# A change to a kernel

A Trainium2 kernel in raw Bass. Each change is traced through the code before it is run; then its result is given, and at the end why.

## The inputs

From the reference program:

~~~python
D_MODEL = 1024
BATCH = 1
SEQ = 512
DEPTH = 1
HEAD_DIM = 64
ROPE_DIM = HEAD_DIM // 4
ROPE_THETA = 500000.0
NORM_EPS = 1e-6
D_FF = 2816
NSA_HEADS = 8
NSA_KV_GROUPS = 2
NSA_HPG = NSA_HEADS // NSA_KV_GROUPS
CMP_BLOCK = 32
CMP_STRIDE = 16
CMP_HIDDEN = 2 * HEAD_DIM
SLC_BLOCK = 64
SLC_TOPN = 16
WIN = 512
Q_BLOCK = 128
FORCE = 1e9
DIL_PAIRS = ((128, 1), (512, 4), (2048, 16))
DIL_GROUPS = len(DIL_PAIRS)
DIL_HEADS = 4
DIL_BLOCK = 128
NSA_Q = NSA_HEADS * HEAD_DIM
NSA_KV = NSA_KV_GROUPS * HEAD_DIM
DIL_W = DIL_HEADS * HEAD_DIM
IN_SIZES = (NSA_Q, 6 * NSA_KV, 3 * NSA_HEADS, 3 * DIL_GROUPS * DIL_W, 2 * D_MODEL)
N_IN = sum(IN_SIZES)
NEG = -1e30
kernel_name = "hybrid_nsa_dilated_macaron_block"
_drawn_inputs = setup_inputs
def setup_inputs(seed: int = 0) -> dict:
    key = jax.random.key(seed)
    ks = jax.random.split(key, 20)
    f32 = jnp.float32
    def w(k, shape, fan_in):
        return jax.random.normal(k, shape, f32) * fan_in ** -0.5
    def gain(k, shape):
        return 1.0 + 0.02 * jax.random.normal(k, shape, f32)
    x = jax.random.normal(ks[0], (BATCH, SEQ, D_MODEL), f32)
    offset = jax.random.randint(ks[1], (BATCH, 1), 0, 4096, dtype=jnp.int32)
    positions = (offset + jnp.arange(SEQ, dtype=jnp.int32)[None, :]).astype(jnp.int32)
    return {
        "x": x,
        "positions": positions,
        "norm_ffn1": gain(ks[2], (DEPTH, D_MODEL)),
        "ffn1_w_in": w(ks[3], (DEPTH, D_MODEL, 2 * D_FF), D_MODEL),
        "ffn1_w_out": w(ks[4], (DEPTH, D_FF, D_MODEL), D_FF),
        "norm_mix": gain(ks[5], (DEPTH, D_MODEL)),
        "w_in": w(ks[6], (DEPTH, D_MODEL, N_IN), D_MODEL),
        "cmp_pos": 0.02 * jax.random.normal(ks[7], (DEPTH, 2, CMP_BLOCK, HEAD_DIM), f32),
        "cmp_w1": w(ks[8], (DEPTH, 2, CMP_BLOCK * HEAD_DIM, CMP_HIDDEN), CMP_BLOCK * HEAD_DIM),
        "cmp_w2": w(ks[9], (DEPTH, 2, CMP_HIDDEN, HEAD_DIM), CMP_HIDDEN),
        "w_branch_nsa": w(ks[10], (DEPTH, NSA_Q, D_MODEL), NSA_Q),
        "w_branch_dil": w(ks[11], (DEPTH, DIL_W, D_MODEL), DIL_W),
        "w_out": w(ks[12], (DEPTH, D_MODEL, D_MODEL), D_MODEL),
        "norm_ffn2": gain(ks[13], (DEPTH, D_MODEL)),
        "ffn2_w_in": w(ks[14], (DEPTH, D_MODEL, 2 * D_FF), D_MODEL),
        "ffn2_w_out": w(ks[15], (DEPTH, D_FF, D_MODEL), D_FF),
        "norm_final": gain(ks[16], (D_MODEL,)),
    }
def setup_inputs(seed=0):
    import zlib
    import numpy as np
    out = dict(_drawn_inputs(seed))
    spreads = {}
    factors = {'norm_ffn1': 6.455,
     'norm_mix': 8.0,
     'cmp_pos': 37.616,
     'norm_ffn2': 18.692,
     'norm_final': 8.163}
    for name, (base, spread) in spreads.items():
        noise = np.random.default_rng([zlib.crc32(name.encode()), seed]).standard_normal(out[name].shape)
        drawn = base * np.exp(spread * noise) if base else spread * noise
        out[name] = __import__('jax').numpy.asarray(drawn.astype(out[name].dtype))
    for name, factor in factors.items():
        out[name] = (out[name] * factor).astype(out[name].dtype)
    return out
~~~

## The kernel

This version passes the check below. Parts that the changes do not touch are left out, as marked.

~~~python
from contextlib import ExitStack
import numpy as np
import concourse.bass as bass
from concourse import mybir
ALU = mybir.AluOpType
ACT = mybir.ActivationFunctionType
AX = mybir.AxisListType
F32 = mybir.dt.float32
F32R = mybir.dt.float32r
BF16 = mybir.dt.bfloat16
I32 = mybir.dt.int32
P = 128
T = 512
D = 1024
FF = 2816
TT = T // P
KD = D // P
# ... lines 18 to 29 left out
EPS = 1e-6
# ... lines 31 to 45 left out
VCOL = 2 * P + NG
# ... lines 47 to 60 left out
    for at in (BANDCOL - NEAR, FARCOL):
# ... lines 62 to 71 left out
def build(nc, x, positions, norm_ffn1, ffn1_w_in, ffn1_w_out, norm_mix, w_in, cmp_pos, cmp_w1, cmp_w2,
# ... lines 73 to 75 left out
    with outer:
        def sem(name):
            return outer.enter_context(nc.semaphore(name))
        edge = [16512]
        def at(name, shape, offset, dt=F32):
            return nc.alloc_sbuf_tensor_at(name, shape, dt, offset=offset)
# ... lines 82 to 91 left out
        x_sums = small("x_sums", [P, 2, TT])
# ... lines 93 to 95 left out
        ROW = 18944
        RAW = ROW + 7 * 2048
# ... lines 98 to 100 left out
        def block_at(i, part=0):
            return MAIN + i * BLOCK + part * 4096
# ... lines 103 to 106 left out
        tmp_b = at("tmp_b", [P, T], ROW + 4 * 2048)
        square = at("square", [P, 2, T], ROW + 5 * 2048)
# ... lines 109 to 111 left out
        w_hi = at("w_hi", [P, 2, KD * VCOL], RAW + 2 * KD * VCOL * 4, F32R)
        w_lo = at("w_lo", [P, 2, KD * VCOL], RAW + 2 * 2 * KD * VCOL * 4, F32R)
        xT = at("xT", [P, KD, T], block_at(0))
        xg_hi = at("xg_hi", [P, KD, T], block_at(2), F32R)
        xg_lo = at("xg_lo", [P, KD, T], block_at(4), F32R)
        xs = at("xs", [P, KD, T], block_at(10))
        x_nat = at("x_nat", [P, TT, D], block_at(8))
# ... lines 119 to 126 stand in the diff
        raws = [w_raw[:, 0, 0:SLOT], w_raw[:, 1, 0:SLOT]]
        raws += [at(f"raw_{r}", [P, SLOT], block_at(12 + r))[:, :] for r in (2, 3, 4)]
        squared = at("squared", [P, KD, T], block_at(0))
        y = at("y", [P, 6, T], block_at(6))
        edge[0] = block_at(6) + 6 * T * 4
# ... lines 132 to 152 left out
        gains = vec_cols[:, 0:32].rearrange("p (n m) -> p n m", n=4)
        pos_t = vec_cols[:, 32:64].rearrange("p (v j) -> p v j", v=2)
        ident = const[:, 0:P]
        ones = const[:, P:2 * P]
# ... lines 157 to 162 left out
        ps = outer.enter_context(nc.psum_tensor("ps", [P, 8, T], F32))
# ... lines 164 to 191 left out
        U_GM, U_BR = {}, {}
# ... lines 193 to 197 left out
        for mm in range(KD // 2):
# ... lines 199 to 205 left out
        U_WO = []
        for mm in range(KD // 2):
# ... lines 208 to 211 left out
        BASE = (1, N_UNITS)
# ... lines 213 to 216 left out
        UNITS = 6
# ... lines 218 to 248 left out
        H1_BANKS, H2_BANKS = (0, 1, 4, 5), (2, 3, 6, 7)
# ... lines 250 to 272 left out
        x_squared = sem("x_after_ffn1_squared")
        pos_landed = sem("positions_landed")
        small_landed = sem("mixer_constants_landed")
# ... lines 276 to 283 stand in the diff
        var_ready = sem("variance_ready")
        std_ready = sem("std_ready")
        diag_ready = sem("rstd_diagonal_ready")
# ... lines 287 to 298 left out
        up_sems = {n: sem(f"up_{n}") for n in per_ffn}
        def up(i, name, value):
            return up_sems[name], value + i * per_ffn[name]
# ... lines 302 to 366 left out
        CH = [("t", U_CTOK, 0, "tok0"), ("t", U_CTOK, 1, "tok1"), ("t", U_K, 0, "ks"), ("t", U_K, 1, "kw")]
# ... lines 368 to 424 left out
        def filled(n):
            c, part = FILL.get(n, (0, (0, 0)))
# ... lines 427 to 493 left out
        def op_landed(eng, i, g, half):
# ... lines 495 to 500 left out
            elif kind == "D":
# ... lines 502 to 505 left out
                eng.wait_ge(raw_landed[r], value + i * RAW_COUNT[r])
            else:
                eng.wait_ge(*up(i, {1: "diff", 3: "t2_ready", 4: "t1_ready", 6: "t4_ready"}[o], n))
# ... lines 509 to 526 stand in the diff
                (at, k, c), src = piece[0], piece[1]
                p0 = piece[2] if len(piece) > 2 else 0
                rows = src.shape[0]
# ... lines 530 to 539 left out
        def load_x(eng, part, m0, m1, n):
            xv = x[0].rearrange("(t p) d -> p t d", p=P)
            for tt in range(0, TT, n):
                eng.dma_start(x_nat[:, tt:tt + n, m0 * P:m1 * P], xv[:, tt:tt + n, m0 * P:m1 * P]).then_inc(x_landed[part], 16)
# ... lines 544 to 562 left out
        def sync_up(sp, i, wi, wd):
            for kind, n, g in SEGMENTS[2:]:
# ... lines 565 to 586 left out
                else:
# ... lines 588 to 590 left out
                    sp.wait_ge(*up(i, "op_lo", 2 * (gd + 2)))
                    load_up(sp, i, n, B11, wi)
                    sp.wait_ge(*up(i, "op_lo", 2 * (gd + 3)))
# ... lines 594 to 601 stand in the diff
        def _(sp):
            load_first(sp, 0, ffn1_w_in)
            load_x(sp, 0, 0, 1, TT)
# ... lines 605 to 671 left out
        def pool_values_by_class(pl, c):
            _, _, tt, name = CH[c]
# ... lines 674 to 679 left out
        def _(pl):
# ... lines 681 to 698 left out
            pl.wait_ge(rope_done, len(ROPED))
            pl.dma_start(gain_row[:, :, :].rearrange("p a c -> p (a c)"),
                         norm_final.rearrange("(a d) -> a d", a=1).broadcast_to([P, D])).then_inc(gain_row_landed, 16)
        def act_split(act, j):
            s = j % 2
            if j >= N_UNITS:
                return
            act.wait_ge(landed[s], landed_at[j])
            if j >= 2:
                done, value = release(before_in_slot(j))
                act.wait_ge(done, value)
            else:
                act.wait_ge(*up(0, "down", 16 * 2 + 4 * (2 + j) + 4))
            w = width_of(j)
            nc.scalar.activation(w_hi[:, s, 0:w], w_raw[:, s, 0:w], ACT.Copy).then_inc(hi_ready, 1)
        def act_first_hi(act, m):
            act.wait_ge(xt_psum, m + 1)
            nc.scalar.activation(xg_hi[:, m, :], x_bank(m), ACT.Copy, scale=gains[:, 0, m:m + 1]).then_inc(g_hi, 1)
        def act_token_squares(act, tt):
            if tt:
                act.wait_ge(*up(0, "nat_squared", tt))
            for part, n in enumerate((1, 1, 2, TT)):
# ... lines 721 to 729 stand in the diff
            nc.scalar.activation(xs[:, m, :], xT[:, m, :], ACT.Copy,
                                 scale=gains[:, 2, m:m + 1]).then_inc(up_sems["xs_ready"], 1)
        def act_std(act, n):
            act.wait_ge(var_ready, n + 1)
            nc.scalar.activation(norm_s[:, 1, :], norm_s[:, 0, :], ACT.Sqrt).then_inc(std_ready, 1)
        def act_exp(act, n):
# ... lines 736 to 739 left out
            if it[0] == "cmp":
                nc.scalar.activation(probs[:, e, :], probs[:, e, :], ACT.Exp, scale=SCALE).then_inc(exp_ready, 1)
# ... lines 742 to 752 left out
            for i, at, w, m, total in parts:
                last = nc.scalar.activation(probs[:, e, i * T + at:i * T + at + w], ps[:, b + i, at:at + w], ACT.Exp,
                                            bias=stat[:, e, 1, m:m + 1], scale=-1.0,
                                            accum_out=stat[:, e, 2, total:total + 1])
# ... lines 757 to 806 left out
        def act_op_half(act, i, g, half):
# ... lines 808 to 810 left out
            part = op_part(g, half)
# ... lines 812 to 816 left out
        def act_chain(act, i, u, n, g):
# ... lines 818 to 824 left out
            elif u == 1:
                act.wait_ge(*up(i, "nat_squared", 8 if i else TT))
            nc.scalar.activation(lane(u, g, n), up_bank("y" if n == 1 else "x", g, u), ACT.Copy).then_inc(up_sems["chain_copied"], 1)
        def act_turned(act, i, u, half, g):
# ... lines 829 to 831 left out
            hi, _, bank = turned(u, half, g)
            nc.scalar.activation(hi, bank, ACT.Copy).then_inc(up_sems["p_hi"], 1)
        def act_silu22(act, i, u, g):
            act.wait_ge(*up(i, "c22", 2 * (u - 1) + g + 1))
            nc.scalar.activation(lane(u, g, 1), lane(u, g, 1), ACT.Silu,
                                 scale=rstd_col[:, 2 * g + 1:2 * g + 2]).then_inc(up_sems["silu22"], 1)
        def act_silu12(act, i, u, g):
            act.wait_ge(*up(i, "product", 14 * (u - 1) + 10 + g + 1))
            act.wait_ge(*up(i, "v11", 2 * (u - 1) + g + 1))
            nc.scalar.activation(lane(u, g, 0), up_bank("x", g, u), ACT.Silu,
                                 scale=rstd_col[:, 2 * g:2 * g + 1]).then_inc(up_sems["silu12"], 1)
        def act_sum(act, i, o):
            act.wait_ge(*up(i, "sum_ready", (S3, S1, S2, S4).index(o) + 1))
            if o == S4:
                act.wait_ge(*up(i, "plain", 1))
            elif o == S3 and i:
                act.wait_ge(wo_psum, KD)
# ... lines 849 to 855 stand in the diff
                act_op(act, i, 1)
                act_nat(act, i, 6)
# ... lines 858 to 860 left out
                nc.scalar.activation(warm[:, :], ones[:, 0:1], ACT.Silu)
            act_sum(act, i, S3)
# ... lines 863 to 871 left out
            for tt in range(TT):
                act.wait_ge(*up(i, "plain", 2 + tt))
                nc.scalar.activation(prod_lane(0, tt % 2, tt // 2), ps[:, tt, 256:512], ACT.Silu,
                                     scale=rstd_col[:, tt:tt + 1]).then_inc(up_sems["silu_plain"], 1)
# ... lines 876 to 911 left out
        def act_down(act, i, d, g0):
# ... lines 913 to 922 left out
            if i == 0 and d == 1:
                act.wait_ge(rope_args, 1)
                nc.scalar.activation(sin_t[:, :], sin_t[:, :], ACT.Sin, scale=0.5).then_inc(rope_sines, 1)
                nc.scalar.activation(cos_t[:, :], cos_t[:, :], ACT.Sin).then_inc(rope_sines, 1)
            if ends:
                nc.scalar.activation(warm[:, :], ones[:, 0:1], ACT.Sqrt)
            act_op(act, i, g0 + 3)
            if not ends:
# ... lines 931 to 945 stand in the diff
        def act_nat(act, i, m):
            act.wait_ge(*up(i, "nat_psum", m + 1))
            nc.scalar.activation(x_nat[:, :, m * P:m * P + P], ps[:, 6 + m % 2, :].rearrange("p (t c) -> p t c", c=P),
                                 ACT.Copy).then_inc(up_sems["nat_ready"], 1)
        def act_nat_squares(act, i, half):
            act.wait_ge(*up(i, "nat_ready", 4 * half + 4))
            for tt in range(TT):
                if half or tt:
                    act.wait_ge(*up(i, "nat_squared", 4 * half + tt))
                nc.scalar.activation(square[:, 0, :], x_nat[:, tt, half * T:half * T + T], ACT.Square,
                                     accum_out=x_sums[:, half, tt:tt + 1]).then_inc(up_sems["nat_squared"], 1)
# ... lines 957 to 967 left out
        def act_final(act):
            sums, var, std = last_stats[:, 0:8], last_stats[:, 8:12], last_stats[:, 12:16]
            for n, (tt, half) in enumerate(LAST_TILES):
                act.wait_ge(*up(1, "added", 16 + n + 1))
                nc.scalar.activation(squared[:, n, :], x_nat[:, tt, half * T:half * T + T], ACT.Square,
                                     accum_out=sums[:, 4 * half + tt:4 * half + tt + 1]).then_inc(fin_squares, 1)
                if half:
                    act.wait_ge(fin_var, tt + 1)
                    nc.scalar.activation(std[:, tt:tt + 1], var[:, tt:tt + 1], ACT.Sqrt).then_inc(fin_std, 1)
                    act.wait_ge(fin_rstd, tt + 1)
                    act.wait_ge(fin_gained, tt + 1)
                    nc.scalar.activation(normed[:, tt, 0:T], x_nat[:, tt, 0:T], ACT.Copy,
                                         scale=rstd_col[:, tt:tt + 1]).then_inc(fin_act, 1)
        @block.scalar
        def _(act):
# ... lines 983 to 987 left out
            nc.scalar.activation(w_hi[:, BASE[0] % 2, 0:T], raws[4][:, 0:T], ACT.Copy).then_inc(first_hi, 1)
            act.wait_ge(gains_ready, 1)
            for m in range(KD):
                act_first_hi(act, m)
                if m == 0:
                    act.wait_ge(pair_landed[0], 32)
                    nc.scalar.activation(w_hi[:, BASE[0] % 2, T:2 * T], raws[4][:, T:2 * T], ACT.Copy).then_inc(
# ... lines 995 to 1010 stand in the diff
                        act_split(act, CH[step[1]][1] + 2)
                elif step[0] == "gates":
# ... lines 1013 to 1025 left out
            for m in range(KD):
# ... lines 1027 to 1029 left out
                nc.scalar.activation(merged[m][0][:, :], gate_args(m)[0], ACT.Copy).then_inc(m_hi, 1)
# ... lines 1031 to 1045 left out
        V = nc.vector
        def dve_split(dve, j, half=None):
            s = j % 2
            if j >= N_UNITS:
                return
            w = width_of(j)
            c = slice(0, w) if half is None else slice(half * w // 2, (half + 1) * w // 2)
            dve.wait_ge(hi_ready, j + 1)
            lo = V.tensor_tensor(w_lo[:, s, c], w_raw[:, s, c], w_hi[:, s, c].bitcast(F32), ALU.subtract)
            if half != 0:
                lo.then_inc(lo_ready, 1)
        def dve_gained_lo(dve, n, m, x):
# ... lines 1058 to 1073 stand in the diff
            dve.wait_ge(std_ready, n + 1)
            link(dve, V.reciprocal(inv, std))
            link(dve, V.tensor_tensor(t, inv, inv, ALU.mult))
            link(dve, V.tensor_tensor(t, t, var, ALU.mult))
            link(dve, V.tensor_scalar(t, t, -0.5, 1.5, ALU.mult, ALU.add))
# ... lines 1079 to 1116 left out
        def dve_chunk(dve, c):
            kind, _, i, name = CH[c]
# ... lines 1119 to 1184 left out
        def dve_factor(dve, n):
# ... lines 1186 to 1201 left out
            elif it[0] == "nsa":
                _, hh, i, qts = it
# ... lines 1204 to 1247 left out
        def dve_op_half(dve, i, g, half):
            part, sl = op_part(g, half), (BASE[i] + g) % 2
# ... lines 1250 to 1289 left out
        def dve_v21(dve, i, u, g):
# ... lines 1291 to 1293 left out
            V.tensor_tensor(lane(u, g, 2), up_bank("y", g, u), lane(u, g, 2), ALU.add).then_inc(up_sems["v21"], 1)
        def dve_prod2(dve, i, u, g):
            dve.wait_ge(*up(i, "v21", 2 * (u - 1) + g + 1))
            dve.wait_ge(*up(i, "silu22", 2 * (u - 1) + g + 1))
            V.scalar_tensor_tensor(out=lane(u, g, 1), in0=lane(u, g, 2), scalar=rstd_col[:, 2 * g + 1:2 * g + 2],
                                   in1=lane(u, g, 1), op0=ALU.mult, op1=ALU.mult).then_inc(up_sems["prod2"], 1)
        def dve_prod1(dve, i, u, g):
            dve.wait_ge(*up(i, "silu12", 2 * (u - 1) + g + 1))
            dve.wait_ge(*up(i, "v11", 2 * (u - 1) + g + 1))
            V.scalar_tensor_tensor(out=lane(u, g, 3), in0=lane(u, g, 3), scalar=rstd_col[:, 2 * g:2 * g + 1],
                                   in1=lane(u, g, 0), op0=ALU.mult, op1=ALU.mult).then_inc(up_sems["prod1"], 1)
        def dve_turned(dve, i, u, half, g):
            dve.wait_ge(*up(i, "p_hi", 4 * u + 2 * half + g + 1))
            hi, lo, bank = turned(u, half, g)
            V.tensor_tensor(lo, bank, hi.bitcast(F32), ALU.subtract).then_inc(up_sems["p_lo"], 1)
        def dve_sum(dve, i, o):
            n = (S3, S1, S2, S4).index(o)
            a11, a21, a12, a22 = (by_half(xs, k, h) for k, h in ((0, 0), (0, 1), (4, 0), (4, 1)))
            if n == 0:
                dve.wait_ge(*up(i, "xs_ready", 4))
            else:
                dve.wait_ge(*up(i, "xs_ready", KD))
                dve.wait_ge(*up(i, "sum_ready", n))
            out_, x, y_, op = {S3: (s3_raw[:, :, :, :], a21, a11, ALU.subtract), S1: (a21, a21, a22, ALU.add),
                               S2: (a11, a11, a21, ALU.subtract), S4: (a12, a12, a11, ALU.add)}[o]
# ... lines 1319 to 1325 stand in the diff
                dve_sum(dve, i, S3)
                dve_op(dve, i, 1)
            for o in (S1, S2, S4) if i else (S1, S2):
# ... lines 1329 to 1332 left out
            dve_sum_lo(dve, i, S3)
# ... lines 1334 to 1341 left out
            for tt in range(TT):
                dve.wait_ge(*up(i, "silu_plain", tt + 1))
                out_ = prod_lane(0, tt % 2, tt // 2)
                V.scalar_tensor_tensor(out=out_, in0=ps[:, tt, 0:256], scalar=rstd_col[:, tt:tt + 1], in1=out_,
                                       op0=ALU.mult, op1=ALU.mult).then_inc(up_sems["prod2" if tt % 2 else "prod1"], 1)
# ... lines 1347 to 1414 left out
        def dve_add(dve, i, d, half, tt):
            if (i, d) == (1, 2):
                dve.wait_ge(*up(i, "down", 16 * d + 8 + LAST_TILES.index((tt, half)) + 1))
            else:
# ... lines 1419 to 1426 stand in the diff
        def dve_down(dve, i, d, g0):
            u = 2 * d + 1
            ends = after("D", d) is None
# ... lines 1430 to 1444 left out
            for tt in range(TT):
                dve_add(dve, i, d, 0, tt)
            if i == 0 and d < 2:
                dve_rope_tables(dve, d)
# ... lines 1449 to 1460 stand in the diff
                dve_diff(dve, i, u + 1)
                dve_op(dve, i, g0 + 4)
                for tt in range(TT):
                    dve_add(dve, i, d, 1, tt)
        def dve_segments(dve, i):
            for kind, n, g0 in SEGMENTS:
                {"P": dve_plain, "U": dve_unit, "D": dve_down}[kind](dve, i, n, g0)
        def dve_operands(dve, i):
            for m in range(KD):
                dve.wait_ge(wo_psum, m + 1)
                V.tensor_tensor(xT[:, m, :], ps[:, wo_bank(m), :], xT[:, m, :], ALU.add).then_inc(x_new, 1)
# ... lines 1472 to 1476 left out
        def dve_final(dve):
            sums, var, std, inv, t = (last_stats[:, a:a + n] for a, n in ((0, 8), (8, 4), (12, 4), (16, 4), (20, 4)))
            dve.wait_ge(gain_row_landed, 16)
            for n, (tt, half) in enumerate(LAST_TILES):
# ... lines 1481 to 1483 left out
                if half == 0:
                    V.tensor_tensor(x_nat[:, tt, 0:T], x_nat[:, tt, 0:T], gain_row[:, 0, :], ALU.mult).then_inc(fin_gained, 1)
# ... lines 1486 to 1499 left out
        def _(dve):
            V.memset(warm[:, :], 0.0)
            V.memset(tmp_b[:, :], 0.0).then_inc(cleared, 1)
# ... lines 1503 to 1509 left out
            for m in range(KD):
                dve_gained_lo(dve, 0, m, x_bank(m))
                V.tensor_scalar(xs[:, m, :], x_bank(m), gains[:, 0, m:m + 1], None,
                                ALU.mult).then_inc(up_sems["xs_ready"], 1)
                if m == 0:
                    dve.wait_ge(up_sems["op_hi"], 1)
                    V.tensor_tensor(w_lo[:, BASE[0] % 2, T:2 * T], raws[4][:, T:2 * T],
                                    w_hi[:, BASE[0] % 2, T:2 * T].bitcast(F32), ALU.subtract).then_inc(up_sems["op_lo"], 1)
                if m in (1, 3, 7):
                    dve_op_half(dve, 0, (m // 2 + 1) // 2 if m < 7 else 1, 1 if m != 3 else 0)
                if m == 3:
                    dve_sum(dve, 0, S3)
# ... lines 1522 to 1534 stand in the diff
                    dve_chunk(dve, 1)
                    dve_split(dve, 2)
                elif step[0] == "chunk":
                    c = step[1]
                    if step[-1] != (0, KD // 2):
                        dve_chunk(dve, c)
                        if ends_unit(c) and c != C_Q + 3:
                            dve_split(dve, CH[c][1] + 2)
# ... lines 1543 to 1556 left out
            for m in range(KD):
# ... lines 1558 to 1566 left out
                V.tensor_tensor(ga, ga, gb, ALU.add).then_inc(merged_ready, 1)
# ... lines 1568 to 1583 left out
        mm = nc.tensor.matmul
        def three_pass(out, pairs, before=None, first=True, final=True):
            for i, ((ah, al), (bh, bl)) in enumerate(pairs):
                if before:
                    before(i)
                mm(out, ah, bh, start=(first and i == 0), stop=False)
                mm(out, ah, bl, start=False, stop=False)
                last = mm(out, al, bh, start=False, stop=(final and i == len(pairs) - 1))
            return last
        def wtile(s, at, c=P):
# ... lines 1594 to 1600 stand in the diff
        def part_of(hi_lo):
            return hi_lo[0][:, :], hi_lo[1][:, :]
        def moving(k):
            return xg_hi[:, k, :], xg_lo[:, k, :]
        def two_products(out, sl, before, low=None):
            for k in range(KD):
                before(k)
                (hi, lo), weights = moving(k), [wtile(sl, (i * KD + k) * P) for i in range(2)]
                for i in range(2):
                    mm(out[i], weights[i][0], hi, start=(k == 0), stop=False)
# ... lines 1611 to 1614 left out
                for i in range(2):
                    last = mm(out[i], weights[i][0], lo, start=False, stop=(k == KD - 1))
                    if k == KD - 1:
                        yield last
        def pe_first_transposes(pe, m0, m1):
            for m in range(m0, m1):
                part = m if m < 2 else 2 if m < 4 else 3
                pe.wait_ge(x_landed[part], 16 * (1, 1, 2, TT)[part])
                if m == 3:
# ... lines 1624 to 1634 stand in the diff
            pe.wait_ge(*up(i, "op_lo", 2 * g + half + 1))
        def pe_turn(pe, i, u, half):
            for g in range(2):
# ... lines 1638 to 1640 left out
                elif i:
                    pe.wait_ge(*up(i, "nat_ready", KD))
# ... lines 1643 to 1646 left out
                last.then_inc(up_sems["transposed"], 1)
        def pe_bank_free(pe, i, u, o, g):
            n, (kind, was) = u - 1, before_unit(u)
            if o == 0:
                if kind == "P":
                    pe.wait_ge(*up(i, "prod2" if g else "prod1", 1))
                elif kind == "D":
                    pe.wait_ge(*up(i, "added", 8 * was + 4 + g + 1))
                else:
                    pe.wait_ge(*up(i, "silu12", 2 * (n - 1) + g + 1))
            elif o == 1:
                if kind == "P":
                    pe.wait_ge(*((x_new, KD) if i else up(i, "xs_ready", KD)))
                elif kind == "D":
                    pe.wait_ge(*up(i, "added", 8 * was + 6 + g + 1))
# ... lines 1662 to 1672 left out
        def pe_plain(pe, i, u, g0):
# ... lines 1674 to 1676 left out
            for k in range(KD):
                sl, half = (BASE[i] + k // 4) % 2, k % 4 // 2
# ... lines 1679 to 1687 left out
                wh, wl = (w[:, sl, (k % 4) * T:(k % 4) * T + T] for w in (w_hi, w_lo))
                if k == KD - 1:
                    pe.wait_ge(g_lo, KD * norm + KD)
                    for tt in range(TT):
# ... lines 1692 to 1694 left out
                        mm(ps[:, tt, :], xg_lo[:, k, tokens], wh, start=False, stop=True).then_inc(up_sems["plain"], 1)
# ... lines 1696 to 1703 left out
                if k == 3:
                    last.then_inc(up_sems["plain"], 1)
                if i == 0 and k == KD - 2:
                    pe_other_gains(pe)
        def pe_unit(pe, i, u, g0):
            n = cols_of(u)
            for o in range(7):
                sl = (BASE[i] + g0 + o) % 2
                if u == 1 and o in SUMS:
                    pe.wait_ge(*up(i, "a_lo", SUMS.index(o) + 1))
                for g in range(2):
                    pe_bank_free(pe, i, u, o, g)
                    bank = up_bank("z" if o == 2 else "y" if o in (1, 6) else "x", g, u)
                    for k in range(4):
# ... lines 1718 to 1724 stand in the diff
                        last = mm(bank, al, wh, start=False, stop=(k == 3), skip_group_check=goes_on)
                    last.then_inc(up_sems["product"], 1)
                if u > 1 and u % 2 and o < 2:
# ... lines 1728 to 1730 left out
        def pe_down_tile(pe, i, d, g0, o, tt, bank, start, stop):
            sl, part = (BASE[i] + g0 + o) % 2, 2 * d + down_part(i, d, o)[0]
            nk = ktiles_of(part)
# ... lines 1734 to 1741 stand in the diff
            last.then_inc(up_sems["down"], 1)
        def pe_down(pe, i, d, g0):
            u = 2 * d + 1
# ... lines 1745 to 1748 left out
            for o in range(2 if ends_all else 4):
                if not ends_all and o == 1:
                    pe.wait_ge(*up(i, "p_lo", 4 * (u + 1)))
                for tt in range(TT):
                    if o == 0 and tt < 2:
                        pe.wait_ge(*up(i, "silu12", 2 * (u - 1) + tt + 1))
                    elif o == 0:
                        pe.wait_ge(*up(i, "v21", 2 * (u - 1) + tt - 1))
                    elif o == 2:
                        pe.wait_ge(*up(i, "added", 8 * d + tt + 1))
                    elif ends_all and tt < 2:
                        pe.wait_ge(*up(i, "v11", 2 * (u - 1) + tt + 1))
                    elif ends_all:
                        pe.wait_ge(*up(i, "p_lo", 4 * u + 2 + tt - 1))
                    bank = ps[:, (H2_BANKS if ends_all and o else H1_BANKS)[tt], :]
# ... lines 1764 to 1772 stand in the diff
                    pe_down_tile(pe, i, d, g0, 2 + h, tt, ps[:, (H2_BANKS if h else H1_BANKS)[tt], :], False, True)
# ... lines 1774 to 1788 stand in the diff
                pe.wait_ge(*up(i, "nat_ready", m - 1))
            for tt in range(TT):
                last = nc.tensor.transpose(ps[:, 6 + m % 2, tt * P:tt * P + P], xT[:, m, tt * P:tt * P + P], ident)
            last.then_inc(up_sems["nat_psum"], 1)
        def pe_chunk(pe, c, part=(0, KD)):
            kind, u, i, name = CH[c]
            sl = u % 2
            bank = ps[:, bank_of(c), :]
            if part[0] == 0 and c == N_PRE:
# ... lines 1798 to 1817 left out
        def pe_scores(pe, n, part=0):
# ... lines 1819 to 1838 left out
            if it[0] == "nsa":
                _, hh, i, qts = it
# ... lines 1841 to 1852 left out
            _, hp, c = it
# ... lines 1854 to 1898 left out
        def pe_values(pe, n):
# ... lines 1900 to 1908 left out
            if it[0] == "nsa":
                _, hh, i, qts = it
# ... lines 1911 to 1921 left out
            _, hp, c = it
# ... lines 1923 to 1936 left out
        def pe_fill(pe, n):
            c, part = FILL[n]
# ... lines 1939 to 1966 left out
        def pe_merge_gate(pe, m, i):
            sl = U_GM[m] % 2
# ... lines 1969 to 1972 left out
        def _(pe):
            pe.wait_ge(cleared, 1)
            for _ in range(3):
                mm(ps[:, 6, :], tmp_b[:, 0:P], tmp_b[:, :], start=True, stop=True)
            pe.wait_ge(const_landed, 16)
            pe.wait_ge(gain_landed, 16)
            nc.tensor.transpose(ps[:, 7, 0:KD], vec_rows[0:KD, :], ident[0:KD, 0:KD]).then_inc(gains_psum, 1)
            pe_first_transposes(pe, 0, 1)
            pe_segments(pe, 0)
            for step in STEPS:
                if step[0] == "first_chunks":
# ... lines 1984 to 1992 stand in the diff
                elif step[0] == "chunk":
                    c = step[1]
# ... lines 1995 to 1998 left out
                elif step[0] == "hidden":
                    pe.wait_ge(tok_ready, 1)
                    pe.wait_ge(var_ready, 2)
# ... lines 2002 to 2007 left out
                elif step[0] == "hidden_t":
                    pe.wait_ge(hid_ready, 1)
                    nc.tensor.transpose(ps[:, 7, 256:256 + P], hid[:, :], ident).then_inc(hidt_psum, 1)
# ... lines 2011 to 2055 left out
            sl = U_WO[0] % 2
# ... lines 2057 to 2063 left out
            for m in range(2, KD):
                sl = U_WO[m // 2] % 2
# ... lines 2066 to 2094 left out
~~~

## The check

Each version is built for the chip and then run in the instruction-level simulator with its race detector on. The run must end, and the outputs must be finite and agree with the reference within bounds. A version can fail by a data race, a semaphore race, a deadlock, NaN or inf, wrong values, a read of memory that it has not written, or a refusal by the build. The simulator fills memory that was never written with NaN and refuses most reads of bytes that still belong to an earlier tile.

## Change 1, to the kernel above

~~~diff
--- before.py
+++ after.py
@@ -119,8 +119,9 @@
         normed = at("normed", [P, TT, D], block_at(2))
         A11, S3, A12, S2, S1, S4, A22 = range(7)
         SUMS = (S3, S2, S1, S4)
-        sum_hi = {o: at(f"sum_hi_{o}", [P, 4, 2, P], block_at(b), F32R) for o, b in ((S3, 13), (S1, 1), (S2, 0))}
-        sum_lo = {o: at(f"sum_lo_{o}", [P, 4, 2, P], block_at(b, 1), F32R) for o, b in ((S3, 13), (S1, 1), (S2, 0))}
+        sum_at = (((S3, 13), (S1, 9), (S2, 8)), ((S3, 13), (S1, 1), (S2, 0)))
+        sum_hi = [{o: at(f"sum_hi_{i}_{o}", [P, 4, 2, P], block_at(b), F32R) for o, b in sum_at[i]} for i in range(2)]
+        sum_lo = [{o: at(f"sum_lo_{i}_{o}", [P, 4, 2, P], block_at(b, 1), F32R) for o, b in sum_at[i]} for i in range(2)]
         pu_hi = [at(f"pu_hi_{u}", [P, 4, T], block_at(b), F32R) for u, b in enumerate((10, 6))]
         pu_lo = [at(f"pu_lo_{u}", [P, 4, T], block_at(b), F32R) for u, b in enumerate((11, 7))]
         scratch = at("scratch", [P, 4, T], block_at(12))
@@ -276,8 +277,9 @@
         tokens_landed = sem("shifted_tokens_landed")
         out_landed = sem("out_landed")
         xt_psum = sem("x_transposed_in_psum")
-        turned_psum = sem("x_after_ffn1_transposed_in_psum")
-        x_feature = sem("x_after_ffn1_copied")
+        x_copied = sem("x_features_copied")
+        x_summed = sem("x_after_ffn1_squares_summed")
+        square_sums = sem("x_after_ffn1_square_sums_in_psum")
         x_new = sem("residual_ready")
         g_hi = sem("xg_hi_ready")
         g_lo = sem("xg_lo_ready")
@@ -509,18 +511,18 @@
         def op_part(g, half):
             w = op_raw(g).shape[1] // 2
             return slice(half * w, (half + 1) * w)
-        def a_part(o, k, g):
-            if o in sum_hi:
-                return sum_hi[o][:, k, g, :], sum_lo[o][:, k, g, :]
+        def a_part(i, o, k, g):
+            if o in sum_hi[i]:
+                return sum_hi[i][o][:, k, g, :], sum_lo[i][o][:, k, g, :]
             kt, tile = {A11: (k, 2 * g), A12: (4 + k, 2 * g), S4: (k, 2 * g + 1), A22: (4 + k, 2 * g + 1)}[o]
             return tuple(t[:, kt, tile * P:tile * P + P] for t in (xg_hi, xg_lo))
         def by_half(t, kt, half):
             return t[:, kt:kt + 4, :].rearrange("p k (g h t) -> p h k g t", g=2, h=2)[:, half]
-        def sum_parts(o):
+        def sum_parts(i, o):
             raw = s3_raw[:, :, :, :] if o == S3 else by_half(xs, *{S1: (0, 1), S2: (0, 0), S4: (4, 0)}[o])
             if o == S4:
                 return raw, by_half(xg_hi, 0, 1), by_half(xg_lo, 0, 1)
-            return raw, sum_hi[o][:, :, :, :], sum_lo[o][:, :, :, :]
+            return raw, sum_hi[i][o][:, :, :, :], sum_lo[i][o][:, :, :, :]
         block = outer.enter_context(nc.Block())
         def load(sp, j, s, pieces):
             for piece in pieces:
@@ -594,8 +596,6 @@
                     load_up(sp, i, n, B12, wi)
                     sp.wait_ge(*up(i, "op_lo", 2 * (gd + 4)))
                     load_up(sp, i, n, B22, wi)
-        def turned_bank(m):
-            return ps[:, (2, 3, 6, 7, 4, 5, 6, 7)[m], :]
         def x_bank(m):
             return ps[:, 4 + m % 4, :]
         @block.sync
@@ -721,9 +721,15 @@
                 act.wait_ge(x_landed[part], 16 * n)
             nc.scalar.activation(square[:, :, :].rearrange("p a c -> p (a c)"), x_nat[:, tt, :], ACT.Square,
                                  accum_out=x_sums[:, 0, tt:tt + 1]).then_inc(up_sems["nat_squared"], 1)
-        def act_turned_hi(act, m):
-            act.wait_ge(turned_psum, m + 1)
-            nc.scalar.activation(xg_hi[:, m, :], turned_bank(m), ACT.Copy, scale=gains[:, 1, m:m + 1]).then_inc(g_hi, 1)
+        def act_first_copy(act, m):
+            act.wait_ge(xt_psum, m + 1)
+            nc.scalar.activation(xT[:, m, :], x_bank(m), ACT.Copy).then_inc(x_copied, 1)
+        def act_mix(act, m):
+            act.wait_ge(*up(0, "added", 16 + m + 1))
+            nc.scalar.activation(xg_hi[:, m, :], xT[:, m, :], ACT.Copy, scale=gains[:, 1, m:m + 1]).then_inc(g_hi, 1)
+            if m >= 2:
+                act.wait_ge(x_summed, m - 1)
+            nc.scalar.activation(square[:, m % 2, :], xT[:, m, :], ACT.Square).then_inc(x_squared, 1)
         def act_gain(act, m):
             act.wait_ge(x_new, m + 1)
             nc.scalar.activation(xg_hi[:, m, :], xT[:, m, :], ACT.Copy, scale=gains[:, 2, m:m + 1]).then_inc(g_hi, 1)
@@ -849,7 +855,7 @@
             elif i:
                 act.wait_ge(*up(i, "nat_psum", KD))
                 act.wait_ge(g_lo, 3 * KD)
-            raw, hi, _ = sum_parts(o)
+            raw, hi, _ = sum_parts(i, o)
             nc.scalar.activation(hi, raw, ACT.Copy).then_inc(up_sems["a_hi"], 1)
         def act_plain(act, i, u, g0):
             if i:
@@ -931,15 +937,8 @@
                 act_op(act, i, g0 + 4)
             elif i == 0:
                 for m in range(4):
-                    act_turned_hi(act, m)
+                    act_mix(act, m)
                 act_split(act, 0)
-                for half in range(2):
-                    for tt in range(TT):
-                        act.wait_ge(*up(i, "added", 8 * d + 4 * half + tt + 1))
-                        if half or tt:
-                            act.wait_ge(x_squared, 4 * half + tt)
-                        nc.scalar.activation(square[:, 0, :], x_nat[:, tt, half * T:half * T + T], ACT.Square,
-                                             accum_out=x_sums[:, half, tt:tt + 1]).then_inc(x_squared, 1)
         def act_segments(act, i):
             for kind, n, g0 in SEGMENTS:
                 {"P": act_plain, "U": act_unit, "D": act_down}[kind](act, i, n, g0)
@@ -995,16 +994,19 @@
                         up_sems["op_hi"], 1)
                 if m in (1, 3, 7):
                     act_op_half(act, 0, (m // 2 + 1) // 2 if m < 7 else 1, 1 if m != 3 else 0)
+                if m % 2:
+                    act_first_copy(act, m - 1)
+                    act_first_copy(act, m)
                 if m in (5, 7):
                     act_token_squares(act, m - 5)
                     act_token_squares(act, m - 4)
             act_segments(act, 0)
             for step in STEPS:
                 if step[0] == "first_chunks":
+                    for m in range(4, KD):
+                        act_mix(act, m)
+                    act_split(act, 1)
                     act_std(act, 1)
-                    for m in range(4, KD):
-                        act_turned_hi(act, m)
-                    act_split(act, 1)
                     act_split(act, 2)
                 elif step[0] == "chunk":
                     if step[-1] != (0, KD // 2) and ends_unit(step[1]):
@@ -1058,16 +1060,25 @@
             dve.wait_ge(g_hi, KD * n + m + 1)
             V.scalar_tensor_tensor(out=xg_lo[:, m, :], in0=x, scalar=gains[:, n, m:m + 1], in1=xg_hi[:, m, :].bitcast(F32),
                                    op0=ALU.mult, op1=ALU.subtract).then_inc(g_lo, 1)
-        def dve_feature(dve, m):
-            V.tensor_copy(xT[:, m, :], turned_bank(m)).then_inc(x_feature, 1)
+        def dve_square_sum(dve, m):
+            dve.wait_ge(x_squared, m + 1)
+            if m:
+                dve.wait_ge(x_summed, m)
+                V.tensor_tensor(tmp_b[:, :], tmp_b[:, :], square[:, m % 2, :], ALU.add).then_inc(x_summed, 1)
+            else:
+                V.tensor_copy(tmp_b[:, :], square[:, 0, :]).then_inc(x_summed, 1)
         def dve_var(dve, n):
             var = norm_s[:, 0, :]
-            if n:
-                dve.wait_ge(*((x_squared, 8) if n == 1 else up(1, "nat_squared", 8)))
+            sums = x_sums[:, 0, :]
+            if n == 1:
+                dve.wait_ge(square_sums, 1)
+                sums = ps[:, 6, 0:P].rearrange("p (t c) -> p t c", c=32)[:, :, 0]
+            elif n:
+                dve.wait_ge(*up(1, "nat_squared", 8))
                 link(dve, V.tensor_tensor(x_sums[:, 0, :], x_sums[:, 0, :], x_sums[:, 1, :], ALU.add))
             else:
                 dve.wait_ge(*up(0, "nat_squared", TT))
-            V.tensor_scalar(var, x_sums[:, 0, :], 1.0 / D, EPS, ALU.mult, ALU.add).then_inc(var_ready, 1)
+            V.tensor_scalar(var, sums, 1.0 / D, EPS, ALU.mult, ALU.add).then_inc(var_ready, 1)
         def dve_rstd(dve, n):
             var, std, inv, t = (norm_s[:, i, :] for i in range(4))
             dve.wait_ge(var_ready, n + 1)
@@ -1319,7 +1330,7 @@
             V.tensor_tensor(out_, x, y_, op).then_inc(up_sems["sum_ready"], 1)
         def dve_sum_lo(dve, i, o):
             dve.wait_ge(*up(i, "a_hi", SUMS.index(o) + 1))
-            raw, hi, lo = sum_parts(o)
+            raw, hi, lo = sum_parts(i, o)
             V.tensor_tensor(lo, raw, hi.bitcast(F32), ALU.subtract).then_inc(up_sems["a_lo"], 1)
         def dve_plain(dve, i, u, g0):
             if i:
@@ -1419,8 +1430,13 @@
                 dve.wait_ge(*up(i, "down", 16 * d + 4 * (2 * half + 1) + tt + 1))
             if d:
                 dve.wait_ge(*up(i, "added", 8 * (d - 1) + 4 * half + tt + 1))
-            elif i:
-                dve.wait_ge(*up(i, "nat_ready", KD))
+            else:
+                dve.wait_ge(*(up(i, "nat_ready", KD) if i else (x_copied, KD)))
+            if i == 0:
+                m = 4 * half + tt
+                V.scalar_tensor_tensor(out=xT[:, m, :], in0=ps[:, H1_BANKS[tt], :], scalar=0.5, in1=xT[:, m, :],
+                                       op0=ALU.mult, op1=ALU.add).then_inc(up_sems["added"], 1)
+                return
             cols = slice(half * T, half * T + T)
             V.scalar_tensor_tensor(out=x_nat[:, tt, cols], in0=ps[:, (H2_BANKS if half and (i, d) == (1, 2) else H1_BANKS)[tt], :], scalar=0.5, in1=x_nat[:, tt, cols],
                                    op0=ALU.mult, op1=ALU.add).then_inc(up_sems["added"], 1)
@@ -1449,12 +1465,13 @@
             dve_op(dve, i, g0 + 3)
             if ends and i == 0:
                 for m in range(4):
-                    dve.wait_ge(turned_psum, m + 1)
-                    dve_gained_lo(dve, 1, m, turned_bank(m))
-                    dve_feature(dve, m)
+                    dve_gained_lo(dve, 1, m, xT[:, m, :])
+                    dve_square_sum(dve, m)
                 dve_split(dve, 0)
-                for tt in range(TT):
-                    dve_add(dve, i, d, 1, tt)
+                for m in range(4, KD):
+                    dve_add(dve, i, d, 1, m - 4)
+                    dve_gained_lo(dve, 1, m, xT[:, m, :])
+                    dve_square_sum(dve, m)
             if not ends:
                 if i == 0 and d:
                     dve_rope_tables(dve, 2)
@@ -1522,13 +1539,9 @@
             dve_segments(dve, 0)
             for step in STEPS:
                 if step[0] == "first_chunks":
+                    dve_split(dve, 1)
                     dve_var(dve, 1)
                     dve_rstd(dve, 1)
-                    for m in range(4, KD):
-                        dve_gained_lo(dve, 1, m, turned_bank(m))
-                    for m in range(4, KD):
-                        dve_feature(dve, m)
-                    dve_split(dve, 1)
                 elif step[0] == "row":
                     dve_row(dve)
                     dve_chunk(dve, 0)
@@ -1594,7 +1607,6 @@
             return w_hi[:, s, at:at + c], w_lo[:, s, at:at + c]
         def pe_row(pe):
             pe.wait_ge(diag_ready, 1)
-            pe.wait_ge(x_feature, KD)
             for tt in range(TT):
                 last = mm(ps[:, 6, tt * P:tt * P + P], ones, tmp_a[:, tt * P:tt * P + P], start=True, stop=True)
             last.then_inc(row_psum, 1)
@@ -1624,11 +1636,13 @@
                     pe.wait_ge(gains_ready, 1)
                 if m > 3:
                     pe.wait_ge(*up(0, "xs_ready", m - 3))
+                    pe.wait_ge(x_copied, m - 3)
                 for tt in range(TT):
                     last = nc.tensor.transpose(x_bank(m)[:, tt * P:tt * P + P], x_nat[:, tt, m * P:m * P + P], ident)
                 last.then_inc(xt_psum, 1)
         def pe_other_gains(pe):
             pe.wait_ge(*up(0, "xs_ready", KD))
+            pe.wait_ge(x_copied, KD)
             pe.wait_ge(vec_landed, 16 * 4)
             nc.tensor.transpose(ps[:, 7, 0:64], vec_rows[:, :], ident[0:64, 0:64]).then_inc(more_gains, 1)
         def pe_op_ready(pe, i, g, half):
@@ -1718,7 +1732,7 @@
                         if g == 0 and k % 2 == 0:
                             pe_op_ready(pe, i, g0 + o, k // 2)
                         wh, wl = (w[:, sl, k * n:k * n + n] for w in (w_hi, w_lo))
-                        ah, al = a_part(o, k, g)
+                        ah, al = a_part(i, o, k, g)
                         goes_on = o > 2
                         mm(bank, ah, wh, start=(k == 0 and not goes_on), stop=False, skip_group_check=goes_on)
                         mm(bank, ah, wl, start=False, stop=False, skip_group_check=goes_on)
@@ -1734,8 +1748,12 @@
             for k in range(nk):
                 if tt == 0 and k % (nk // 2) == 0:
                     pe_op_ready(pe, i, g0 + o, k // (nk // 2))
-                ph, pl = (p[part % 2][:, k, tt * P:tt * P + P] for p in (pu_hi, pu_lo))
-                wh, wl = (w[:, sl, k * T:k * T + T] for w in (w_hi, w_lo))
+                if i == 0:
+                    ph, pl = (w[:, sl, k * T + tt * P:k * T + tt * P + P] for w in (w_hi, w_lo))
+                    wh, wl = (p[part % 2][:, k, :] for p in (pu_hi, pu_lo))
+                else:
+                    ph, pl = (p[part % 2][:, k, tt * P:tt * P + P] for p in (pu_hi, pu_lo))
+                    wh, wl = (w[:, sl, k * T:k * T + T] for w in (w_hi, w_lo))
                 mm(bank, ph, wh, start=(k == 0 and start), stop=False)
                 mm(bank, ph, wl, start=False, stop=False)
                 last = mm(bank, pl, wh, start=False, stop=(stop and k == nk - 1))
@@ -1764,9 +1782,6 @@
                     pe_down_tile(pe, i, d, g0, o, tt, bank, ends_all or o % 2 == 0, not ends_all and o % 2 == 1)
                     if o == 0 and tt in ((1,) if d == 0 else (0, 2)):
                         pe_turn(pe, i, u, 1 if d == 0 else tt // 2)
-                    elif i == 0 and d == 2 and o == 2 and tt == 0:
-                        pe.wait_ge(*up(0, "added", 8 * d + 4))
-                        pe_turn_x(pe, 0)
             if ends_all:
                 pe.wait_ge(*up(i, "p_lo", 4 * (u + 1)))
                 for tt, h in LAST_TILES:
@@ -1774,15 +1789,11 @@
         def pe_segments(pe, i):
             for kind, n, g0 in SEGMENTS:
                 {"P": pe_plain, "U": pe_unit, "D": pe_down}[kind](pe, i, n, g0)
-        def pe_turn_x(pe, m0):
-            for m in range(m0, m0 + 4):
-                if m == 0:
-                    pe.wait_ge(*up(0, "v21", 2 * (UNITS - 1)))
-                elif m == 6:
-                    pe.wait_ge(x_feature, 4)
-                for tt in range(TT):
-                    last = nc.tensor.transpose(turned_bank(m)[:, tt * P:tt * P + P], x_nat[:, tt, m * P:m * P + P], ident)
-                last.then_inc(turned_psum, 1)
+        def pe_square_sums(pe):
+            pe.wait_ge(x_summed, KD)
+            for tt in range(TT):
+                last = mm(ps[:, 6, 32 * tt:32 * tt + 32], tmp_b[:, tt * P:tt * P + P], ones[:, 0:32], start=True, stop=True)
+            last.then_inc(square_sums, 1)
         def pe_nat(pe, i, m):
             pe.wait_ge(x_new, m + 1)
             if m >= 2:
@@ -1984,9 +1995,8 @@
                     pe.wait_ge(lo_ready, 1)
                     pe.wait_ge(*up(0, "added", 16 + 4 + 2))
                     def operands(k):
-                        if k == 2:
-                            pe.wait_ge(*up(0, "added", 24))
-                            pe_turn_x(pe, 4)
+                        if k == 6:
+                            pe_square_sums(pe)
                         pe.wait_ge(g_lo, KD + k + 1)
                     for last in two_products((ps[:, 0, :], ps[:, 1, :]), 0, operands):
                         last.then_inc(proj_psum, 1)
~~~

### Trace

1. Hunks in order.
- Sums: for i=0, S1 and S2 move from blocks 1/0 to 9/8; i=1 keeps 1/0.
- Semaphores: `turned_psum` and `x_feature` go; `x_copied`, `x_summed`, `square_sums` come.
- `a_part` and `sum_parts` take `i`; `turned_bank` goes.
- ACT: `act_first_copy` (x_bank to xT) and `act_mix` (xg_hi, square) come; the token squares after FFN1 go.
- ACT main: copies at odd m; mixes 4..7 before `act_std`.
- DVE: `dve_square_sum` into tmp_b; `dve_var(1)` reads PSUM bank 6; `dve_add` for i=0 updates xT.
- PE: `pe_row` loses a wait, the first transposes and `pe_other_gains` wait on `x_copied`, `pe_down_tile` swaps operands for i=0, and `pe_square_sums` replaces `pe_turn_x`.

2. Layout. x_nat is 4*1024*4 = 16384 bytes from block 8. With 8192-byte blocks, tt=0,1 fill block 8, tt=2 fills block 9's first 4096 bytes and tt=3 its second. S1_hi overwrites tt=2; S1_lo overwrites tt=3. Do earlier readers finish? PE transposes: ACT waited `xt_psum` up to 8 in `act_first_hi`. ACT squares: tt=3 waits `nat_squared` 3, so tt=0..2 are complete before any later ACT write. S1_lo is written by DVE after `a_hi` 3, which ACT increments after the tt=3 square; ACT is strict FIFO. Closed.

3. xT in blocks 0,1 is now live all through FFN1. S1/S2 of i=0 left those blocks. Could s3_raw lie there? Its address is left out, but for i=1 `dve_sum(S3)` needs only `xs_ready` 4, at a time when xT is still being read for x_nat, so an address in blocks 0/1 would already damage the kernel that passes. For i=1, `nat_psum` KD still guards the S1/S2 writes over xT.

4. First copies. ACT at m=1 copies 0,1; at m=3 copies 2,3; at m=5, 4,5; at m=7, 6,7. PE transpose m=4 waits `x_copied` 1, m=5 waits 2, m=7 waits 4: all available after ACT's m=3. ACT m=4 needs `xt_psum` 5, reachable. `pe_other_gains` waits `x_copied` 8 at k=6; ACT reaches that after the transposes, and `xs_ready` 8 already demanded all of them. The steps ahead of the last copies include first_hi, fed by PE's transposes, and op_half, fed by DMA. No cycle is visible. Unit 1 reuses banks 4..7 only after that PE wait.

5. ACT's copy of x_bank(m) and DVE's `dve_gained_lo`/xs reads of x_bank(m) are not ordered: DVE starts at `g_hi` m+1, and ACT may copy at the same time. Is it a fault? Both are reads, so no bytes change. The Trainium skill's PSUM page states that on hardware even ScalarE-read with VectorE-read on one bank and quadrant raises a collision. Whether the simulator's bank check counts read against read is not shown by any printed line. This stays open as a risk; a happens-before race needs a write, and there is none here.

6. `pe_down_tile`, i=0. Stationary `w[:, sl, k*512+tt*128 : +128]`, moving `p[:, k, 0:512]`. Output partition c holds feature 512*half+128*tt+c and the columns hold 512 tokens, which fills one bank exactly. The three products are w_hi*p_hi, w_hi*p_lo, w_lo*p_hi, the right set. `dve_add` uses m = 4*half+tt, matching xT[:, m, :]. Token order in pu is natural, since the old form took tile tt at tt*P for x_nat[:, tt].

7. Tile tt=0 now reads all tokens of pu. Are they ready? For o=1 PE waits `p_lo` 4*(u+1) ahead of every tile. For o=0 the wait would be in left-out lines 1745 to 1748; the printed loop has no `p_lo` wait between tiles in that pass. A single wait before the loop is the natural reading, and no printed line contradicts it. Weight readiness is taken at tt=0 for every k, as before.

8. `dve_add`, i=0. d=0 waits `x_copied` 8, covering xT's ACT writes; d=1,2 wait `added` 8*(d-1)+4*half+tt+1, the previous write of the same m. One operand is PSUM, the other SBUF: legal. Count per FFN remains 24, so the offset for i=1 holds.

9. d=2 tail. DVE adds m=0..3 (added 17..20). ACT mix(0) waits 17 and writes xg_hi[0]; are PE's reads of xg over? `added` 17 follows a `down` of segment D2, which PE issues after all five units, and MATMULs complete in order. DVE gained_lo(0) waits `g_hi` 9. Mix(2) waits `x_summed` 1, so square slot 0 is consumed; mix(7) waits 6, which frees slot 1 of m=5. DVE sum m waits `x_squared` m+1 and its own `x_summed` m before rereading tmp_b. tmp_b's earlier PE readers, the warm-up matmuls and the transposes of `pe_turn`, are complete, since DVE's adds wait for a later `down`.

10. Progress there. ACT split(0) waits `down` 32+8+4 = 44; PE's o=2 needs added 17..20 only. DVE split(0) follows, then add(4) with `down` 45. ACT mix(4) waits added 21; gained_lo(4) waits `g_hi` 13. ACT split(1) waits `down` 48. `hi_ready` comes in the order 0,1,2 and DVE takes them in that order. No wait points backwards.

11. PE first_chunks: `lo_ready` 1 and added 22 free banks 0,1. At k=6, `x_summed` 8 requires mix(7) and sum(7), neither of which needs chunk results. Then four fp32 matmuls write bank 6 columns 32*tt..+31, each a [128 tokens, 32] closed group. start=True clears bits only, so the earlier columns keep their data. Earlier readers of bank 6 were the turned tiles, done before the DVE adds. DVE reads column 0 of each group of 32, giving [P, 4] sums of squares per token, the same quantity as before. Slice `[:, :, 0]` matches `var`'s [P, TT].

12. Removed waits. `pe_row` dropped `x_feature` 8; its bank 6 is protected by `diag_ready`, which follows `dve_var`'s read through std and rstd. The dropped `added` 24 wait for banks 4,5 is replaced by `x_summed` 8 at k=6, since DVE adds precede those sums. ACT's gains[:, 1] was ready under the old chain through `added`, and the new wait is on `added` too. Is square[:, 1], newly used late, aliased? Lines 109 to 111 are left out; no printed line puts a live tensor there.

13. Weighing. The forecast is that the version builds, ends and agrees. The riskiest new access is the down product reading all tokens at tt=0 and adding into xT; it closes on the `p_lo` 4*(u+1) wait for o=1 and on `(x_copied, KD)` for the add. What remains against it is the unordered ACT/DVE read pair on x_bank, then unseen aliases of square[:, 1].

Verdict before the run: it passes the check (chance of passing: 77 in 100).

### Result

The version failed with a data race.

~~~text
PsumBankConflict: PSUM bank conflict (core 0): Activation READ(ps) and the earlier DVE READ(ps) both use PSUM bank 4, partitions 0-31, and nothing orders them: the earlier instruction is DVE instruction #6 and engine Activation is only synchronized with DVE instructions through #5.
Prior Instruction I-2153 : DVE TensorScalarPtr out=[dt.float32@xs_71_set:[[4096, 128], [1, 512]]] in=[dt.float32@ps_set+2048:[[4096, 128], [1, 512]], dt.float32@vec_cols_51_set:[[64, 128], [1, 1]]] op0=AluOpType.mult reverse0=False op1=AluOpType.bypass reverse1=False apply_transpose=False is_tensor_scalar_addr=False is_scalar_tensor_tensor=False is_tensor_tensor_scan=False negate_second_output=False  update:S[up_xs_ready]++1
Current Instruction I-726 : ACT Activation wait:S[x_transposed_in_psum]>=1 out=[dt.float32@xT_68_set:[[4096, 128], [1, 512]]] in=[dt.float32@ps_set+2048:[[4096, 128], [1, 512]], 0, 1, 0] func=ActivationFunctionType.Copy  update:S[x_features_copied]++1
~~~

## Trying a fix

Step 5 left this fault open as a risk. In PSUM bank 4, `act_first_copy` reads `x_bank(0)` having waited only on `xt_psum`, while DVE instruction #6 reads it for `xs`. The repair must make the copy follow that read, whose increment is `xs_ready` m+1.

~~~diff
--- before.py
+++ after.py
@@ -724,4 +724,5 @@
         def act_first_copy(act, m):
             act.wait_ge(xt_psum, m + 1)
+            act.wait_ge(*up(0, "xs_ready", m + 1))
             nc.scalar.activation(xT[:, m, :], x_bank(m), ACT.Copy).then_inc(x_copied, 1)
         def act_mix(act, m):
~~~

DVE's `xs` read is its last of `x_bank(m)`, so the wait orders all eight copies after both DVE reads. DVE needs only `g_hi` m+1 and earlier operand halves, which ACT issues before that copy, so no cycle shows in the printed lines. The remaining risk is a fault hidden behind this one: the `p_lo` wait ahead of the first down tile, or an unseen alias of `xT` or `square` in left-out lines. Chance of passing: 80 in 100.

The patched version passed the check.

The run confirms that the added `xs_ready` wait removes the conflict, and shows no second fault; the patched version was not run on a chip. The patch cures the fault and keeps the whole change. It gives up the overlap of ACT's copy with DVE's reads of the same bank, which is the overlap that is not allowed. The `xt_psum` wait beside it adds no order, since ACT met the same count in `act_first_hi` before the copy. The word "must" in the try is stricter than the rule: DVE's reads ordered after the copy would also be apart from it.

## Why change 1 failed

The Trainium skill's PSUM page decides the case: a ScalarE read and a VectorE read of one bank and quadrant collide when they overlap, and colliding reads mostly return wrong data. Before the change, DVE waited `g_hi` for ACT's one read, and PE refilled the bank only after `xs_ready`. A chip would be harmed whenever the two reads overlap.

The trace in hindsight. Step 5 found the exact pair and went wrong in its ruling: "Both are reads, so no bytes change" and "a happens-before race needs a write, and there is none here". It cited the page's collision of two reads, then left the matter as a risk. That rule needs no write, and the check reported the pair because nothing orders the two reads. The missing order stood in the printed code, since the wait in `act_first_copy` is on PE.

Step 13 ranked the down product and its add into xT as riskiest and put this pair after them, although it had shown waits that close the add and none that orders the two reads. The patched version passed with the add and the down product as the change wrote them.

Step 2 also skipped S2's move: its hi and lo parts lie over x_nat tt=0 and tt=1. Those squares are complete by the `nat_squared` 3 wait, so that omission changed nothing.

To carry over. When a change adds an access to a PSUM bank and quadrant that another engine also uses, look for a chain of waits that orders the two accesses, in either direction, since on trn2 two engines that overlap there collide, read against read included and at any columns. A wait on the PE producer alone does not give that order.
